# Reordering of the Strassen–Winograd product sequence for the MLP (the FIRST1 and FIRST2 lists)

A Trainium2 kernel in Tile, reviewed for correctness before it was run.

## The reference

~~~python
import jax, jax.numpy as jnp
from jax import lax
import numpy as np
D_MODEL = 1024
BATCH = 1
SEQ = 128
DEPTH = 1
DEC_BATCH = 1
DEC_SEQ = 512
PAST_LEN = 128
GRID_W = 64
HEAD_DIM = 64
A_HEADS = 8
A_KV_HEADS = 2
B_HEADS = 8
A_WIDTH = A_HEADS * HEAD_DIM
A_KV_WIDTH = A_KV_HEADS * HEAD_DIM
B_WIDTH = B_HEADS * HEAD_DIM
D_FF = 4 * D_MODEL
WIN_H = 8
WIN_W = 16
Q_BLOCK = 128
ROPE_BASE = 10000.0
ROPE_PAIRS = HEAD_DIM // 4
RMS_EPS = 1e-6
N_MOD = 6
IN_SPLITS = (A_WIDTH, A_KV_WIDTH, A_KV_WIDTH, B_WIDTH, B_WIDTH, B_WIDTH, D_MODEL, D_MODEL)
IN_WIDTH = sum(IN_SPLITS)
SPLIT_POINTS = tuple(int(i) for i in np.cumsum(IN_SPLITS)[:-1])
NEG_INF = -1e30
kernel_name = 'hybrid_dit_gqa_natten_prefix_step'
def _rmsnorm(x, g):
    xf = x.astype(jnp.float32)
    inv = lax.rsqrt(jnp.mean(xf * xf, axis=-1, keepdims=True) + RMS_EPS)
    return (xf * inv).astype(x.dtype) * g
def _modulation(cvec, w_mod, b_mod):
    m = jax.nn.silu(cvec) @ w_mod + b_mod
    return jnp.split(m[:, None, :], N_MOD, axis=-1)
def _axial_rope_tables(t):
    pos = jnp.arange(t, dtype=jnp.int32)
    row = (pos // GRID_W).astype(jnp.float32)
    col = (pos % GRID_W).astype(jnp.float32)
    inv = ROPE_BASE ** (-jnp.arange(ROPE_PAIRS, dtype=jnp.float32) / ROPE_PAIRS)
    ang_r = row[:, None] * inv
    ang_c = col[:, None] * inv
    return jnp.cos(ang_r), jnp.sin(ang_r), jnp.cos(ang_c), jnp.sin(ang_c)
def _rot(x, cos, sin):
    cos = cos[None, :, None, :].astype(x.dtype)
    sin = sin[None, :, None, :].astype(x.dtype)
    x1, x2 = x[..., :ROPE_PAIRS], x[..., ROPE_PAIRS:]
    return jnp.concatenate([x1 * cos - x2 * sin, x1 * sin + x2 * cos], axis=-1)
def _axial_rope(x, tables):
    cr, sr, cc, sc = tables
    half = HEAD_DIM // 2
    return jnp.concatenate([_rot(x[..., :half], cr, sr), _rot(x[..., half:], cc, sc)], axis=-1)
def _block_attention(q, k, v):
    b, t, h, dh = q.shape
    kv = k.shape[2]
    rep = h // kv
    nb = t // Q_BLOCK
    qb = q.reshape(b, nb, Q_BLOCK, kv, rep, dh).transpose(1, 0, 2, 3, 4, 5)
    scale = dh ** -0.5
    def one(qblk):
        s = jnp.einsum('bqgrd,bkgd->bgrqk', qblk, k).astype(jnp.float32) * scale
        p = jax.nn.softmax(s, axis=-1).astype(v.dtype)
        return jnp.einsum('bgrqk,bkgd->bqgrd', p, v)
    o = lax.map(one, qb)
    return o.transpose(1, 0, 2, 3, 4, 5).reshape(b, t, h * dh)
def _neighbourhood_attention(q, k, v, ctx_k, ctx_v, rel_bias):
    b, t, h, dh = q.shape
    rows = t // GRID_W
    wh = min(WIN_H, rows)
    ww = WIN_W
    scale = dh ** -0.5
    qg = q.reshape(b, rows, GRID_W, h, dh)
    kg = k.reshape(b, rows, GRID_W, h, dh)
    vg = v.reshape(b, rows, GRID_W, h, dh)
    col = jnp.arange(GRID_W, dtype=jnp.int32)
    cstart = jnp.clip(col - ww // 2, 0, GRID_W - ww)
    col_mask = (col[None, :] >= cstart[:, None]) & (col[None, :] < cstart[:, None] + ww)
    dc_idx = jnp.clip(col[None, :] - col[:, None] + WIN_W - 1, 0, 2 * WIN_W - 2)
    n_loc = wh * GRID_W
    def row_block(r):
        rs = jnp.clip(r - wh // 2, 0, rows - wh)
        kr = lax.dynamic_slice_in_dim(kg, rs, wh, axis=1)
        vr = lax.dynamic_slice_in_dim(vg, rs, wh, axis=1)
        qr = lax.dynamic_index_in_dim(qg, r, axis=1, keepdims=False)
        s_loc = jnp.einsum('bqhd,bnkhd->bhqnk', qr, kr).astype(jnp.float32) * scale
        dr_idx = rs + jnp.arange(wh, dtype=jnp.int32) - r + WIN_H - 1
        bias = rel_bias[:, dr_idx[None, :, None], dc_idx[:, None, :]].astype(jnp.float32)
        s_loc = jnp.where(col_mask[:, None, :], s_loc + bias[None], NEG_INF).reshape(b, h, GRID_W, n_loc)
        s_ctx = jnp.einsum('bqhd,bkhd->bhqk', qr, ctx_k).astype(jnp.float32) * scale
        p = jax.nn.softmax(jnp.concatenate([s_loc, s_ctx], axis=-1), axis=-1).astype(v.dtype)
        o = jnp.einsum('bhqn,bnhd->bqhd', p[..., :n_loc], vr.reshape(b, n_loc, h, dh))
        return o + jnp.einsum('bhqk,bkhd->bqhd', p[..., n_loc:], ctx_v)
    o = lax.map(row_block, jnp.arange(rows, dtype=jnp.int32))
    return o.transpose(1, 0, 2, 3, 4).reshape(b, t, h * dh)
def _mixer_inputs(h, w_in, q_norm_g, k_norm_g):
    b, t, _ = h.shape
    aq, ak, av, bq, bk, bv, ga, gb = jnp.split(h @ w_in, SPLIT_POINTS, axis=-1)
    aq = _rmsnorm(aq.reshape(b, t, A_HEADS, HEAD_DIM), q_norm_g)
    ak = _rmsnorm(ak.reshape(b, t, A_KV_HEADS, HEAD_DIM), k_norm_g)
    av = av.reshape(b, t, A_KV_HEADS, HEAD_DIM)
    bq = bq.reshape(b, t, B_HEADS, HEAD_DIM)
    bk = bk.reshape(b, t, B_HEADS, HEAD_DIM)
    bv = bv.reshape(b, t, B_HEADS, HEAD_DIM)
    return aq, ak, av, bq, bk, bv, ga, gb
def _merge(a_o, b_o, ga, gb, w_br_a, w_br_b, w_out):
    m = jax.nn.sigmoid(ga) * (a_o @ w_br_a) + jax.nn.sigmoid(gb) * (b_o @ w_br_b)
    return m @ w_out
def _mlp(h, w_mlp_in, w_mlp_out):
    return jnp.square(jax.nn.relu(h @ w_mlp_in)) @ w_mlp_out
def _context_layer(x, c_ctx, lp):
    (w_mod, b_mod, n1, n2, w_in, qg, kg, nat_bias, w_br_a, w_br_b, w_out, w1, w2) = lp
    sh1, sc1, g1, sh2, sc2, g2 = _modulation(c_ctx[None, :], w_mod, b_mod)
    h = _rmsnorm(x, n1) * (1 + sc1) + sh1
    aq, ak, av, bq, bk, bv, ga, gb = _mixer_inputs(h, w_in, qg, kg)
    a_o = _block_attention(aq, ak, av)
    b_o = _block_attention(bq, bk, bv)
    x = x + g1 * _merge(a_o, b_o, ga, gb, w_br_a, w_br_b, w_out)
    h2 = _rmsnorm(x, n2) * (1 + sc2) + sh2
    x = x + g2 * _mlp(h2, w1, w2)
    return x, (ak, av, bk, bv)
def _latent_layer(x, c, ctx_ak, ctx_av, ctx_bk, ctx_bv, lp):
    (w_mod, b_mod, n1, n2, w_in, qg, kg, nat_bias, w_br_a, w_br_b, w_out, w1, w2) = lp
    t = x.shape[1]
    sh1, sc1, g1, sh2, sc2, g2 = _modulation(c, w_mod, b_mod)
    h = _rmsnorm(x, n1) * (1 + sc1) + sh1
    aq, ak, av, bq, bk, bv, ga, gb = _mixer_inputs(h, w_in, qg, kg)
    tables = _axial_rope_tables(t)
    aq = _axial_rope(aq, tables)
    ak = _axial_rope(ak, tables)
    a_o = _block_attention(aq, jnp.concatenate([ctx_ak, ak], axis=1), jnp.concatenate([ctx_av, av], axis=1))
    b_o = _neighbourhood_attention(bq, bk, bv, ctx_bk, ctx_bv, nat_bias)
    x = x + g1 * _merge(a_o, b_o, ga, gb, w_br_a, w_br_b, w_out)
    h2 = _rmsnorm(x, n2) * (1 + sc2) + sh2
    return x + g2 * _mlp(h2, w1, w2)
def setup_inputs(seed: int = 0) -> dict:
    key = jax.random.key(seed)
    ks = jax.random.split(key, 24)
    nrm = jax.random.normal
    f32 = jnp.float32
    d = D_MODEL
    return {
        'x_prompt': nrm(ks[0], (BATCH, SEQ, d), f32),
        'x_sample': nrm(ks[1], (DEC_BATCH, DEC_SEQ, d), f32),
        'cache_a_k': nrm(ks[2], (DEC_BATCH, DEPTH, PAST_LEN, A_KV_HEADS, HEAD_DIM), f32),
        'cache_a_v': nrm(ks[3], (DEC_BATCH, DEPTH, PAST_LEN, A_KV_HEADS, HEAD_DIM), f32),
        'cache_b_k': nrm(ks[4], (DEC_BATCH, DEPTH, PAST_LEN, B_HEADS, HEAD_DIM), f32),
        'cache_b_v': nrm(ks[5], (DEC_BATCH, DEPTH, PAST_LEN, B_HEADS, HEAD_DIM), f32),
        'c': nrm(ks[6], (DEC_BATCH, d), f32),
        'c_ctx': nrm(ks[7], (d,), f32),
        'w_mod': nrm(ks[8], (DEPTH, d, N_MOD * d), f32) * (0.5 * d ** -0.5),
        'b_mod': nrm(ks[9], (DEPTH, N_MOD * d), f32) * 0.01,
        'norm1_g': 1.0 + 0.01 * nrm(ks[10], (DEPTH, d), f32),
        'norm2_g': 1.0 + 0.01 * nrm(ks[11], (DEPTH, d), f32),
        'w_in': nrm(ks[12], (DEPTH, d, IN_WIDTH), f32) * d ** -0.5,
        'q_norm_g': 1.0 + 0.01 * nrm(ks[13], (DEPTH, HEAD_DIM), f32),
        'k_norm_g': 1.0 + 0.01 * nrm(ks[14], (DEPTH, HEAD_DIM), f32),
        'nat_bias': nrm(ks[15], (DEPTH, B_HEADS, 2 * WIN_H - 1, 2 * WIN_W - 1), f32) * 0.1,
        'w_br_a': nrm(ks[16], (DEPTH, A_WIDTH, d), f32) * A_WIDTH ** -0.5,
        'w_br_b': nrm(ks[17], (DEPTH, B_WIDTH, d), f32) * B_WIDTH ** -0.5,
        'w_out': nrm(ks[18], (DEPTH, d, d), f32) * d ** -0.5,
        'w_mlp_in': nrm(ks[19], (DEPTH, d, D_FF), f32) * d ** -0.5,
        'w_mlp_out': nrm(ks[20], (DEPTH, D_FF, d), f32) * D_FF ** -0.5,
        'final_norm_g': 1.0 + 0.01 * nrm(ks[21], (d,), f32),
    }
def reference(x_prompt, x_sample, cache_a_k, cache_a_v, cache_b_k, cache_b_v, c, c_ctx,
              w_mod, b_mod, norm1_g, norm2_g, w_in, q_norm_g, k_norm_g, nat_bias,
              w_br_a, w_br_b, w_out, w_mlp_in, w_mlp_out, final_norm_g):
    xp = x_prompt
    xs = x_sample
    ak_l, av_l, bk_l, bv_l = [], [], [], []
    for l in range(DEPTH):
        lp = (w_mod[l], b_mod[l], norm1_g[l], norm2_g[l], w_in[l], q_norm_g[l], k_norm_g[l],
              nat_bias[l], w_br_a[l], w_br_b[l], w_out[l], w_mlp_in[l], w_mlp_out[l])
        xp, (ak, av, bk, bv) = _context_layer(xp, c_ctx, lp)
        ak_l.append(ak)
        av_l.append(av)
        bk_l.append(bk)
        bv_l.append(bv)
        xs = _latent_layer(xs, c, cache_a_k[:, l], cache_a_v[:, l], cache_b_k[:, l], cache_b_v[:, l], lp)
    y_prompt = _rmsnorm(xp, final_norm_g)
    y_sample = _rmsnorm(xs, final_norm_g)
    new_a_k = jnp.stack(ak_l, axis=1)
    new_a_v = jnp.stack(av_l, axis=1)
    new_b_k = jnp.stack(bk_l, axis=1)
    new_b_v = jnp.stack(bv_l, axis=1)
    return (y_prompt, y_sample, new_a_k, new_a_v, new_b_k, new_b_v)
_drawn_inputs = setup_inputs
def setup_inputs(seed=0):
    import zlib
    import numpy as np
    out = dict(_drawn_inputs(seed))
    spreads = {}
    factors = {'cache_a_k': 8.0,
     'cache_a_v': 8.0,
     'cache_b_k': 5.364,
     'cache_b_v': 4.339,
     'b_mod': 3.775,
     'norm1_g': 6.096,
     'norm2_g': 8.0,
     'q_norm_g': 8.0,
     'k_norm_g': 5.818,
     'nat_bias': 8.0,
     'final_norm_g': 5.519}
    for name, (base, spread) in spreads.items():
        noise = np.random.default_rng([zlib.crc32(name.encode()), seed]).standard_normal(out[name].shape)
        drawn = base * np.exp(spread * noise) if base else spread * noise
        out[name] = __import__('jax').numpy.asarray(drawn.astype(out[name].dtype))
    for name, factor in factors.items():
        out[name] = (out[name] * factor).astype(out[name].dtype)
    return out
~~~

## The kernel before

This version passed the check below.

Parts that the change does not touch are left out, as marked.

~~~python
import math
from contextlib import ExitStack
import numpy as np
import concourse.bass as bass
import concourse.tile as tile
from concourse import mybir
from concourse._compat import with_exitstack
F32 = mybir.dt.float32
F32R = mybir.dt.float32r
AF = mybir.ActivationFunctionType
OP = mybir.AluOpType
AX = mybir.AxisListType
P = 128
NT = 640
HT = 320
KT = 8
EPS = 1e-6
FIRST = (4, 0, 5)
AFILL = (21, 29, 1, 10, 2, 6, 3, 14, 22)
BFILL = (30, 11, 7, 15, 12, 8, 16, 13, 9, 17)
GATES = (21, 29, 22, 30)
STEP = {"pa": 2100, "pp": 2500}
UNIT = 440
WPO = 4
WP1 = 0
KPOOL = 0
QPOOL = 1
QB = 1
QO = 0
QD = 0
QG = 1
QM = 1
LASTO = (0, 2, 1)
NG = 2
MCOST = 1500
LAG = (0, 4)
MAN = (0,)
NSMALL = 348
QP = 2
Q0P = 0
RL = 1
OU = 1800
MG = 2
W2P = 2
WARM = (15, 3, 2, 5, 0, 0, 3)
NMS = 9
W0P = 0
WAH = (4, 6)
NST = 3
NB = 4
NU = 6
NR = 5
BLKPOOL = (("A12", "A22"), ())
AUTO = (0, 0)
LAG3 = 5
POW = 0
SQP = 0
LOTAIL = tuple(("S4", n) for n in range(4))
NSUM = (1, 2)
TP = 4
TQ = 2
P3 = 8
GPV = 1
LOACC = (("in", 21, 22), ("in", 29, 30), ("in", 20, 23), ("in", 25, 26), ("in", 28, 34), ("br", 0, 8))
FINP = ()
HALVES = (slice(0, HT), slice(HT, NT))
@with_exitstack
def trunk_layer(ctx: ExitStack, tc: tile.TileContext, xT, small_in, wmodA, wmodB, tabs, cacheK, cacheV, bias,
                w_in, w_br, w_out, w1, w2, yT, akT, avT, bkT, bvT):
    nc = tc.nc
    PE, ACT, DVE = nc.tensor, nc.scalar, nc.vector
    MISC = nc.gpsimd
    DQ = (nc.gpsimd, nc.sync, nc.scalar)
    cst = ctx.enter_context(tc.tile_pool(name="cst", bufs=1))
    sp = ctx.enter_context(tc.tile_pool(name="sp", bufs=1))
    wp = ctx.enter_context(tc.tile_pool(name="wp", bufs=1))
    hp_ = ctx.enter_context(tc.tile_pool(name="hp", bufs=1))
    banks = ExitStack()
    ctx.callback(banks.close)
    BANKS = {"pp": {"g": 2, "s": 3, "t": 2, "o": 1}, "pa": {"S": 2, "t": 2, "o": 1, "g": 1}}
    psum = {}
    def open_banks(kind, name):
        banks.close()
        psum["p"] = banks.enter_context(tc.tile_pool(name=name, bufs=1, space=bass.MemoryType.PSUM, reuse_waits="tile"))
# ... lines 85 to 89 left out
    def open_phase(name, nu):
        phase.close()
        cur["p"] = phase.enter_context(tc.tile_pool(name=name, bufs=1, reuse_waits="tile"))
        cur["nu"] = nu
        return cur["p"]
    def u(name, dt=F32):
        return cur["p"].tile([P, NT], dt, tag="u", bufs=cur["nu"], name=name)
    def h_pair(name):
        return tuple(hp_.tile([P, NT], F32R, tag="h", bufs=16, name=name + x) for x in "hl")
    def o_tile(name, dt=F32):
        return hp_.tile([P, NT], dt, tag="o", bufs=9, name=name)
    def v_tile(name):
        return cur["v"].tile([P, NT], F32R, tag="v", bufs=16, name=name)
    def tt_tile(name):
        return cur["p"].tile([P, NT], F32R, tag="tt", bufs=12, name=name)
    def small(name, n=2, bufs=24):
        return sp.tile([P, n], F32, tag=f"s{n}", bufs=bufs, name=name)
    def ps_(tag, name):
        return psum["p"].tile([P, 512], F32, tag=tag, bufs=psum["n"][tag], name=name)
    def ps_g():
        return ps_("g", "pg")
    def ps_2():
        return psum["p"].tile([P, 2, 512], F32, tag="S", bufs=2, name="pss")
# ... lines 113 to 122 left out
    pk = cst.tile([P, NSMALL], F32, name="pk")
# ... lines 124 to 128 left out
    ones = cst.tile([P, P], F32, name="ones")
    DVE.memset(ones, 1.0 / 1024.0)
    eps = cst.tile([P, 1], F32, name="eps")
    DVE.memset(eps, EPS)
    qg = cst.tile([P, 1], F32, name="qg")
    DVE.tensor_scalar(qg, qk_g[:, 0:1], 0.125, None, op0=OP.mult)
    MS, W0S = {}, {}
    def mod_load(f, qs=range(2)):
        for q in qs:
            st = p0.tile([P, 1024], F32, tag="ms", bufs=NMS, name="ms")
            nc.sync.dma_start(st, wmodA[f, :, q * 1024:(q + 1) * 1024])
            MS[f, q] = st
    def w0_load(q):
        for n in FIRST:
            W0S[n, q] = p0.tile([P, 256], F32, tag="ws", bufs=6, name="ws")
            nc.sync.dma_start(W0S[n, q], w_in[n][:, q * 256:(q + 1) * 256])
    xs = []
    def x_load(i):
        x = p0.tile([P, 2, NT], F32, tag="x2", bufs=4, name=f"x{i}")
# ... lines 148 to 156 left out
    sc_e = cst.tile([P, KT, 2], F32, name="sc_e")
    dr = ctx.enter_context(tc.tile_pool(name="dr", bufs=1, space=bass.MemoryType.DRAM))
    silu = dr.tile([2, KT, P], F32, name="silu")
    b1 = cst.tile([P, 48], F32, name="b1")
# ... lines 161 to 194 left out
    class Weights:
# ... lines 196 to 201 left out
        def feed(self):
            while self.nd < len(self.order) and self.busy < NST:
                key, src = self.order[self.nd]
                self.st[key] = st = wp.tile([P, KT, P], F32, tag="st", bufs=NST, name="wst")
# ... lines 206 to 208 left out
        def conv(self):
# ... lines 210 to 213 left out
            if key in EXTRA:
                self.extra = True
                hi, lo = (dp.tile([P, KT, P], F32R, tag="w4" + x, bufs=1, name="w4") for x in "hl")
            else:
                hi, lo = (wp.tile([P, KT, P], F32R, tag="w" + x, bufs=3, name="w" + x) for x in "hl")
# ... lines 219 to 253 left out
    OPS = []
    WPOOLSET = {("out", n) for n in range(WPO, KT)} | {("w1", n) for n in range(WP1)}
    EXTRA = {("out", 4), ("w1", 0)}
    LOSET = {(x, n) for x, a, b in LOACC for n in range(a, b) if x != "in" or n not in GATES[2:]}
    W = Weights()
# ... lines 259 to 272 left out
    SEGS = {0: ((slice(0, P), 0), (slice(P, HT), 1)), 1: ((slice(HT, NT), 1),),
# ... lines 274 to 290 left out
    W0 = [tuple(p0.tile([P, KT, P], F32R, tag="w0", bufs=6, name="w0") for _ in "hl") for _ in FIRST]
# ... lines 292 to 302 left out
    def mod_rows(f, eng=ACT):
        rows[f] = p0.tile([P, 256], F32, tag="mrow", bufs=2, name="mrow")
# ... lines 305 to 359 left out
    def silu_rows():
        t, r = p0.tile([P, 16], F32, name="silu_c"), p0.tile([P, P], F32, name="silu_r")
# ... lines 362 to 443 left out
    spill = [dr.tile([P, NT], F32, name=f"gate{n}") for n in GATES]
    cos, sin = (kp.tile([P, 512], F32, name=x) for x in ("cos", "sin"))
    nc.sync.dma_start(cos, tabs[0])
    nc.sync.dma_start(sin, tabs[1])
    cv = kp.tile([P, NT], F32, name="cv")
    nc.sync.dma_start(cv, cacheV)
    SHUF = [(i + 16) % 32 for i in range(32)]
    def r_(name, dt=F32):
        return kp.tile([P, 512], dt, tag="r", bufs=NR, name=name)
    def rf(name):
        return kp.tile([P, 512], F32, tag="rf", bufs=2, name=name)
    def qs_tile():
        return kp.tile([P, NT], F32R, tag="qs", bufs=6, name="qs")
    def kt_tile(name):
        return kp.tile([P, 896], F32R, tag="k", bufs=8, name=name)
# ... lines 459 to 489 left out
    def kr_tile():
        return kp.tile([P, 896], F32, tag="kr", bufs=1, name="kr")
# ... lines 492 to 507 left out
    def v_stack(raw, cvp, bank=ps_x):
        v = kp.tile([P, 6 * 256], F32R, tag="V", bufs=2, name="vst")
# ... lines 510 to 533 left out
    SUMS, RC = {}, {}
# ... lines 535 to 595 left out
    BQ = ((P, 320, 1, 320), (192, 384, 0, 0), (448, 384, 0, P), (576, 320, 1, 0))
    BP = (320, 0, 0, 0)
    KROWS = (((0, 192, 0), (192, HT, 320)), ((HT, 576, 448), (576, NT, 832)))
    VROWS = (((0, P, 0), (P, HT, 192)), ((HT, 576, 384), (576, NT, P)))
    BG = (((5, 0, (64, 0, 256, 128)),), ((2, 0, (192, 128)), (3, 1, (256, 0))), ((4, 2, (128, 0)), (1, None, ())))
    EDGE = [tuple(kp.tile([P, 256], F32R, name=f"e{x}{i}") for x in "hl") for i in range(2)]
# ... lines 602 to 604 left out
    class HeadB:
# ... lines 606 to 610 left out
        def prefetch(self):
            self.bt = [kp.tile([P, NT], F32, tag="bt", bufs=4, name="bt") for _ in range(2)]
# ... lines 613 to 714 left out
    AQ, BQS, BK, BV = {}, {}, {}, {}
    after = []
    AO = [None] * 4
    BO = [None] * 4
# ... lines 719 to 829 left out
    F = Filler()
# ... lines 831 to 846 left out
    AK = k_stack(k_split(kraw, NT + P), 1, NT + P, (DQ[1],) * 2)
# ... lines 848 to 913 left out
    cur["v"] = v_pool.enter_context(tc.tile_pool(name="v", bufs=1, side="right", reuse_waits="tile"))
    mod_pool = ExitStack()
    ctx.callback(mod_pool.close)
    dp = mod_pool.enter_context(tc.tile_pool(name="mods", bufs=1, reuse_waits="tile"))
    parts = cst.tile([P, 2, 32, 2], F32, name="parts")
    mods = parts[:, 0]
    MODS = [*range(8), *(8 * i + f for f in range(KT) for i in (1, 2)), *range(24, 32)]
# ... lines 921 to 927 left out
            DVE.tensor_mul(m, m, wide(gn[:, 1, n0 - 16:n1 - 16]))
        else:
            DVE.tensor_add(m, m, wide(bm[:, 16 + n0:16 + n1]))
    def late_mods():
        cb = [tt_tile("cb") for _ in range(4)]
        for i in range(2):
            for q in range(2):
                MISC.dma_start(r32(cb[2 * q + i][:, :512]),
                               silu[i, 4 * q:4 * q + 4].rearrange("k p -> (k p)").partition_broadcast(P))
        for n in MODS:
            st = dp.tile([P, 1024], F32, tag="ms", bufs=3, name="wmt")
            DQ[QM].dma_start(st, wmodB[n])
            for q in range(2):
                for i in range(2):
                    t = dp.tile([P, 512], F32, tag="mt", bufs=2, name="mt")
                    DVE.scalar_tensor_tensor(t, st[:, q * 512:(q + 1) * 512], 1.0, r32(cb[2 * q + i][:, :512]), op0=OP.mult,
                                             op1=OP.mult, accum_out=parts[:, q, n, i:i + 1])
                if q == 0:
                    yield
            if n in (7, 31):
                mods_done(n - 7, n + 1)
            elif 16 <= n < 24 and n % MG == MG - 1:
                mods_done(n - 8 - MG + 1, n - 8 + 1)
                mods_done(n - MG + 1, n + 1)
            yield
    lm = late_mods()
    lm_n = [0, 0]
    def mod_step(n=1):
        for _ in range(min(n, 64 - lm_n[0])):
            next(lm)
            lm_n[0] += 1
    def mod_pace(used, pe=3220):
        lm_n[1] = min(lm_n[1] + pe - used, 4000)
        while lm_n[1] > 0 and lm_n[0] < 64:
            mod_step()
            lm_n[1] -= MCOST
    def mod(chunk, f):
        return mods[:, 8 * chunk + f]
    def sigmoid(ps, s=None):
        s = s or u("sg")
        ACT.activation(s[:, :HT], ps, AF.Exp, scale=-1.0)
        ACT.activation(s[:, :HT], s[:, :HT], AF.Ln, bias=1.0)
        ACT.activation(s[:, :HT], s[:, :HT], AF.Exp, scale=-1.0)
        return s
    class Units:
        n = 0
        def ps(self):
            self.n += 1
            return (ps_g, ps_s, ps_t, ps_s, ps_g, ps_s, ps_t)[self.n % 7]()[:, :HT]
    un = Units()
    manual = ExitStack()
    ctx.callback(manual.close)
    if MAN:
        manual.enter_context(tc.manual_schedule(engines={(DVE.engine, ACT.engine, PE.engine)[i] for i in MAN}))
    AOS, BOS = [], []
    for j in range(4):
        for src, dst in ((AO[j], AOS), (BO[j], BOS)):
            d = (tt_tile("osh"), o_tile("osl", F32R))
            split(d, src)
            dst.append(d)
    M = []
    for n in range(KT):
        wa, wb = (None if g in GATES else W.get("in", g) for g in (18 + n, 26 + n))
        wr = W.get("br", n)
        m = (v_tile("mh"), v_tile("ml"))
        sg = {}
        for i, w in enumerate((wa, wb)):
            for h in range(2):
                if w is None:
                    s = u("sg")
                    MISC.dma_start(s[:, :HT], spill[GATES.index(18 + 8 * i + n)][:, HALVES[h]])
                    sg[i, h] = sigmoid(s[:, :HT], s)
                    continue
                ps = un.ps()
                gemm(ps, w, H1, h)
                sg[i, h] = sigmoid(ps)
            if w is not None:
                W.done()
                for h in range(2):
                    mod_pace(650)
        for h in range(2):
            sl = HALVES[h]
            for i, src in enumerate((AOS, BOS)):
                ps = un.ps()
                gemm(ps, wr, src, h, range(4 * i, 4 * i + 4))
                DVE.tensor_mul(sg[i, h][:, :HT], ps, sg[i, h][:, :HT])
            DVE.tensor_add(sg[0, h][:, :HT], sg[0, h][:, :HT], sg[1, h][:, :HT])
            ACT.activation(m[0][:, sl], sg[0, h][:, :HT], AF.Copy)
            DVE.tensor_sub(m[1][:, sl], sg[0, h][:, :HT], r32(m[0][:, sl]))
            mod_pace(2600 if n < KT - 1 else 5000)
        W.done()
        M.append(m)
    mod_step(16 - lm_n[0])
    def order(n, tail):
        a = [(i, h) for i in range(n - tail) for h in range(2)]
        return a + [(i, h) for h in range(2) for i in range(n - tail, n)]
    side = []
    def unit(w, x, h):
        ps = un.ps()
        flush_later()
        for k in range(KT):
            gemm_k(ps, w, x, h, k, k, k == 0, k == KT - 1)
            if k == 3 and side:
                side.pop(0)()
        if side:
            side.pop(0)()
        return ps
    def units(todo, x, late):
        bank = [un.ps() for _ in todo]
        for ks in (range(late), range(late, KT)):
            for ps, (w, h) in zip(bank, todo):
                for k in ks:
                    gemm_k(ps, w, x, h, k, k, k == 0, k == KT - 1)
                if side:
                    side.pop(0)()
        return bank
    def add_gated(n, ps, h, chunk):
        off = HALVES[h].start
        for sl, g in SEGS[h]:
            DVE.scalar_tensor_tensor(X1[n][:, sl], ps[:, sl.start - off:sl.stop - off], mod(chunk, n)[:, g:g + 1],
                                     X1[n][:, sl], op0=OP.mult, op1=OP.add)
    def norm_pieces(acc, last, rstd, h, apply):
        return [lambda: None] * LAG[h] + [lambda: rstd_half(acc, last, rstd, HALVES[h])] + [lambda f=f: apply(range(f, min(f + NG, KT)))
                                                     for f in range(0, KT, NG)]
    def norm2(fs, h):
        mod_step(16 + 4 * (fs.stop + -fs.stop % MG) - lm_n[0])
        modulate([(H2[f], X1[f], mod(2, f), mod(1, f)) for f in fs], rstd2, h)
    X1 = {}
    acc2, rstd2 = u("acc2"), u("rstd2")
    H2 = [h_pair(f"hh{f}") for f in range(KT)]
    Wt = {}
    for n, h in order(KT, 4):
        if n not in Wt:
            Wt[n] = W.get("out", n)
            X1[n] = o_tile(f"x1_{n}")
            nc.sync.dma_start(X1[n], xT[:, n, :])
        ps = unit(Wt[n], M, h)
        if h:
            W.done("out", n)
        add_gated(n, ps, h, 0)
        sq = sq_add(acc2, X1[n], n, HALVES[h])
        if n < KT - 4 or h == 0 and n < KT - 1:
            mod_pace(OU)
        elif n == KT - 1:
            side += norm_pieces(acc2, sq, rstd2, h, lambda fs, h=h: norm2(fs, h))
    def final(fs, sl):
        for f in fs:
            DVE.tensor_mul(X1[f][:, sl], X1[f][:, sl], rstd3[:, sl])
            (nc.sync, nc.scalar)[f % 2].dma_start(yT[:, f, sl], X1[f][:, sl])
    def relu2(dst, src, h):
        r, sl = u("rl"), HALVES[h]
        ACT.activation(r[:, :HT], src, AF.Relu)
        if RL:
            ACT.activation(r[:, :HT], r[:, :HT], AF.Square)
            ACT.activation(dst[0][:, sl], r[:, :HT], AF.Copy)
        else:
            ACT.activation(dst[0][:, sl], r[:, :HT], AF.Square)
        def rest():
            if not RL:
                DVE.tensor_mul(r[:, :HT], r[:, :HT], r[:, :HT])
            DVE.tensor_sub(dst[1][:, sl], r[:, :HT], r32(dst[0][:, sl]))
        flush_later(posts)
        posts.append(rest)
    T = [{}, {}, {}]
    L0, L1 = slice(0, HT), slice(HT, NT)
    def t_pieces(k):
        raw = {}
        def cut(dst, src, sl0, sl1):
            ACT.activation(dst[0][:, sl0], src, AF.Copy)
            later.append(lambda: DVE.tensor_sub(dst[1][:, sl1], src, r32(dst[0][:, sl0])))
        def p0():
            if k == 2:
                mod_step(64 - lm_n[0])
            for i in range(3):
                T[i][k] = tt_tile(f"t{i + 1}_{k}")
            for i in range(2):
                raw[i] = u("hr")
                DVE.tensor_add(raw[i], r32(H2[k + 4 * i][0]), r32(H2[k + 4 * i][1]))
            raw[2] = u("t12")
            DVE.tensor_sub(raw[2][:, L0], raw[0][:, L1], raw[0][:, L0])
            cut((T[0][k], T[0][k]), raw[2][:, L0], L0, L1)
        def p1():
            DVE.tensor_sub(raw[2][:, L1], raw[1][:, L1], raw[2][:, L0])
            cut((T[1][k], T[1][k]), raw[2][:, L1], L0, L1)
        def p2():
            DVE.tensor_sub(raw[0][:, L0], raw[1][:, L1], raw[0][:, L1])
            cut((T[2][k], T[2][k]), raw[0][:, L0], L0, L1)
        def p2b():
            t4[k] = tp2.get()
            DVE.tensor_sub(t4[k], raw[1][:, L0], raw[2][:, L1])
        def p3():
            cut(H2[k], t4[k], L1, L1)
            for t in H2[k + 4]:
                ACT.activation(t[:, L1], r32(t[:, L1]), AF.Copy, scale=-1.0)
        return [p0, p1, p2, p2b, p3]
    def natural(k0, sl):
        return lambda k: (H2[k0 + k][0][:, sl], H2[k0 + k][1][:, sl])
    def formed(i):
        return lambda k: (T[i - 1][k][:, L0], T[i - 1][k][:, L1])
    FIRST1 = [("A11", 0), ("A22", 0), ("S3", 0), ("S3", 1), ("A22", 1), ("A12", 0), ("A11", 1), ("S2", 0), ("A12", 1),
              ("S1", 0), ("S2", 1), ("S3", 2), ("S4", 0), ("A22", 2), ("S1", 1), ("A11", 2), ("S4", 1), ("A12", 2),
              ("S2", 2), ("S3", 3), ("S1", 2), ("A22", 3), ("A11", 3), ("S4", 2), ("A12", 3), ("S2", 3)]
    FIRST0 = [("A11", 0), ("A11", 1), ("A11", 2), ("A12", 0), ("A12", 1), ("A11", 3), ("A12", 2), ("A12", 3)]
    FIRST2 = [("A11", 0), ("S1", 3, 1), ("A11", 1), ("S4", 3, 1), ("A12", 0), ("A12", 1),
              ("A11", 2), ("A11", 3), ("A12", 2), ("A12", 3)]
    def products():
        for c in range(4):
            for o, n in FIRST1 if c else ():
                yield 1, c, n, o
            for x in FIRST2 if c else FIRST0:
                yield (1 if len(x) > 2 else 2), c, x[1], x[0]
            for o in ("S3", "A22", "S2", "S1", "S4"):
                for n in range(4):
                    yield 2, c, n, o
    SEQ = list(products())
    class Operands:
        def __init__(self):
            self.st = {}
            self.loads = []
            for l, c, n, o in SEQ:
                k = (l, c, n, "A" if o in ("A11", "A12") else "B")
                if k not in self.loads:
                    self.loads.append(k)
            self.t = {}
            self.nl = self.nc = 0
            self.busy = {"A": 0, "B": 0}
        def src(self, l, c, n, e):
            return (w1[8 * c + 2 * n + e] if l == 1 else w2[c, 2 * n + e]).rearrange("p (k n) -> p k n", k=KT)
        def feed(self):
            while self.nl < len(self.loads):
                l, c, n, x = self.loads[self.nl]
                if x == "A":
                    if W.nd < len(W.order) or W.busy + self.busy["A"] >= NST:
                        return
                    t = wp.tile([P, KT, P], F32, tag="st", bufs=NST, name="wst")
                else:
                    if not bp or self.busy["B"] >= NB:
                        return
                    t = bp[0].tile([P, KT, P], F32, tag="sb", bufs=NB, name="wsb")
                nc.sync.dma_start(t, self.src(l, c, n, x == "B"))
                self.st[l, c, n, x] = t
                if x == "B":
                    nc.gpsimd.dma_start(t[:, 0:4], self.src(l, c, n, 0)[:, 0:4], accum_op=OP.add)
                self.busy[x] += 1
                self.nl += 1
        def free(self, *k):
            del self.st[k]
            self.busy[k[3]] -= 1
        def conv(self):
            self.feed()
            l, c, n, o = SEQ[self.nc]
            k = (l, c, n, "A" if o in ("A11", "A12") else "B")
            t = self.st[k]
            t = t[:, 0:4] if o in ("A11", "S3", "S2", "S4") else t[:, 4:8]
            w = wp.tile([P, KT, P], F32R, tag="w" + "hl"[self.nc % 2], bufs=3, name="wb")
            ACT.activation(w[:, 0:4], t, AF.Copy)
            if (l, c) == (2, 3) and (o, n) in LOTAIL:
                ACT.activation(w[:, 4:8], t, AF.Copy, scale=-1.0)
                nc.gpsimd.dma_start(w[:, 4:8], t.bitcast(F32R), accum_op=OP.add)
            else:
                (nc.gpsimd if o in BLKPOOL[l - 1] else DVE).tensor_sub(w[:, 4:8], t, r32(w[:, 0:4]))
            if o in ("S3", "S2", "A22"):
                e, half = {"S3": (1, 1), "S2": (0, 1), "A22": (1, 0)}[o]
                nc.gpsimd.dma_start(t, self.src(l, c, n, e)[:, 4 * half:4 * half + 4], accum_op=OP.add)
            elif o in ("A12", "S4"):
                self.free(*k)
            self.t[SEQ[self.nc]] = w
            W.live += 1
            self.nc += 1
            self.feed()
        def ahead(self):
            self.feed()
            while self.nc < len(SEQ) and W.live < 6 and (SEQ[self.nc][0], *SEQ[self.nc][1:3],
                                                         "A" if SEQ[self.nc][3] in ("A11", "A12") else "B") in self.st:
                self.conv()
        def get(self, x):
            while x not in self.t:
                self.conv()
            return self.t.pop(x)
    bp, pp8 = [], []
    def bank():
        return pp8[0].tile([P, 512], F32, tag="b", bufs=8, name="b")[:, :HT]
    class Temps:
        def __init__(self):
            self.spare = []
        def get(self):
            if not self.spare:
                t = u("tp")
                self.spare += [t[:, L0], t[:, L1]]
            return self.spare.pop(0)
    class Pair:
        pass
    tp1, tp2 = Temps(), Temps()
    pairs, HID, OPD = {}, {}, {}
    XOF = {"A11": "B11", "A12": "B21", "S3": "T3", "S2": "T2", "A22": "T4", "S1": "T1", "S4": "N22"}
    XN = {"A11": natural(0, L0), "A12": natural(4, L0), "S3": formed(3), "S2": formed(2), "A22": natural(0, L1),
          "S1": formed(1), "S4": natural(4, L1)}
    def opd(c, name):
        if (c, name) not in OPD:
            OPD[c, name] = (bp[0].tile([P, 8, HT], F32R, tag="op3", bufs=1, name="op") if len(OPD) % 3 == 2 else
                            m.tile([P, 8, HT], F32R, tag="op", bufs=2, name="op"))
        return OPD[c, name]
    def hid_raw(c, b):
        if (c, b) not in HID:
            HID[c, b] = m.tile([P, 4, HT], F32, tag=f"hid{b}", bufs=1, name=f"hid{b}")
        return HID[c, b]
    def operand(c, name, ks=slice(0, 4)):
        t, src = opd(c, name), hid_raw(c, {"B11": 11, "B21": 21, "T4": 21, "N22": 22}.get(name, 12))[:, ks]
        hi, lo = t[:, ks], t[:, 4 + ks.start:4 + ks.stop]
        if name == "N22":
            ACT.activation(hi, src, AF.Copy, scale=-1.0)
            DVE.scalar_tensor_tensor(lo, src, -1.0, r32(hi), op0=OP.mult, op1=OP.subtract)
        else:
            ACT.activation(hi, src, AF.Copy)
            DVE.tensor_sub(lo, src, r32(hi))
    def t_raw(c, name, ks=slice(0, 4)):
        b11, b12, b21, b22 = (hid_raw(c, b)[:, ks] for b in (11, 12, 21, 22))
        if name == "T3":
            DVE.tensor_sub(b12, b22, b12)
        elif name == "T2":
            DVE.tensor_add(b12, b12, b11)
        elif name == "T4":
            DVE.tensor_sub(b21, b21, b12)
        else:
            DVE.tensor_sub(b12, b22, b12)
    def relu2r(dst, src):
        ACT.activation(dst, src, AF.Relu)
        ACT.activation(dst, dst, AF.Square)
    def layer1(c, n, o, b, p):
        if o == "A11":
            p.pv, p.w, p.x = tp1.get(), tp1.get(), tp2.get()
            ACT.activation(p.pv, b, AF.Copy)
        if o == "A12":
            relu2r(hid_raw(c, 11)[:, n], b)
        if o in ("A11", "S3") and hasattr(p, "bA11") and hasattr(p, "bS3"):
            DVE.tensor_add(p.w, p.pv, p.bS3)
            if hasattr(p, "bA22"):
                DVE.tensor_sub(p.x, p.bA22, p.w)
        if o == "S2":
            DVE.tensor_add(p.x, p.x, b)
            relu2r(hid_raw(c, 21)[:, n], p.x)
        if o == "S1":
            DVE.tensor_sub(p.w, b, p.w)
            relu2r(hid_raw(c, 22)[:, n], p.w)
        if o == "S4":
            DVE.tensor_sub(p.pv, p.pv, b)
            relu2r(hid_raw(c, 12)[:, n], p.pv)
    def gate_half(i, src, h, g=None):
        g = (mods if g is None else g)[:, 24 + i]
        off = HALVES[h].start
        for sl, j in SEGS[h]:
            DVE.scalar_tensor_tensor(X1[i][:, sl], src[:, sl.start - off:sl.stop - off], g[:, j:j + 1],
                                     X1[i][:, sl], op0=OP.mult, op1=OP.add)
    nrm = {0: [], 1: []}
    direct = {0: [], 1: []}
    def done_half(i, h):
        x, first_, last_ = X1[i][:, HALVES[h]], not nrm[h], len(nrm[h]) == KT - 1
        if first_:
            nrm[h].append(tt_tile("acc3"))
        else:
            nrm[h].append(None)
        acc = r32(nrm[h][0][:, L0])
        q = acc if first_ else r32(tt_tile("sq3")[:, L0])
        ACT.activation(q, x, AF.Square)
        if len(nrm[h]) > KT - NSUM[h]:
            direct[h].append(q)
        elif not first_:
            (nc.gpsimd if SQP else DVE).tensor_add(acc, acc, q)
        ACT.activation(x, x, AF.Copy, scale=gn[:, 2, i:i + 1])
        if last_:
            rs = r32(tt_tile("rstd3")[:, L0])
            def norm():
                b = bank()
                for k, a in enumerate([acc] + direct[h]):
                    PE.matmul(b, ones, a, start=k == 0, stop=k == NSUM[h])
                if POW:
                    DVE.tensor_scalar(rs, b, EPS, -0.5, op0=OP.add, op1=OP.pow)
                else:
                    ACT.activation(rs, b, AF.Ln, bias=eps)
                    ACT.activation(rs, rs, AF.Exp, scale=-0.5)
            def final(f):
                y = X1[f][:, HALVES[h]]
                (DVE if h or f not in FINP else nc.gpsimd).tensor_mul(y, y, rs)
                (nc.sync, nc.scalar)[f % 2].dma_start(yT[:, f, HALVES[h]], y)
            side.extend([lambda: None] * (0 if h else LAG3) + [norm] + [lambda f=f: final(f) for f in range(KT)])
    WS = [None] * 4
    def fold(n):
        for h in range(2):
            gate_half(2 * n + 1, WS[n], h, neg)
    def layer2(c, n, o, b, p):
        if c < 3:
            if o == "A11":
                WS[n] = tp1.get()
                ACT.activation(WS[n], b, AF.Copy)
                gate_half(2 * n, WS[n] if GPV else b, 1)
            elif o == "S3":
                DVE.tensor_add(WS[n], WS[n], b)
            else:
                e, h = {"A12": (0, 0), "A22": (1, 0), "S2": (1, 0), "S1": (1, 1), "S4": (0, 1)}[o]
                gate_half(2 * n + e, b, h, neg if o == "S4" else None)
            return
        if o == "A11":
            p.pv = tp1.get()
            ACT.activation(p.pv, b, AF.Copy)
            gate_half(2 * n, b, 1)
        if o == "A12":
            gate_half(2 * n, b, 0)
            done_half(2 * n, 0)
        if o == "S3":
            DVE.tensor_add(p.pv, p.pv, b)
        if o == "A22":
            p.x = tp2.get()
            DVE.tensor_sub(p.x, b, p.pv)
            gate_half(2 * n + 1, p.pv, 1, neg)
        if o == "S2":
            DVE.tensor_add(p.x, p.x, b)
            gate_half(2 * n + 1, p.x, 0)
            done_half(2 * n + 1, 0)
        if o == "S1":
            gate_half(2 * n + 1, b, 1)
            done_half(2 * n + 1, 1)
        if o == "S4":
            gate_half(2 * n, b, 1, neg)
            done_half(2 * n, 1)
    OPS.append(Operands())
    v_pool.close()
    m = ctx.enter_context(tc.tile_pool(name="ops", bufs=1, side="right", reuse_waits="tile"))
    neg = parts[:, 1]
    def pairs_pool():
        mod_pool.close()
        bp.append(ctx.enter_context(tc.tile_pool(name="pairs", bufs=1, reuse_waits="tile")))
# ... lines 1359 to 1392 left out
    pp8.append(ctx.enter_context(tc.tile_pool(name="pp8", bufs=1, space=bass.MemoryType.PSUM, reuse_waits="tile")))
    side += [lambda: None] * P3 + [p for k in range(4) for p in t_pieces(k)[TP:] + [lambda: None]]
    OPS[0].ahead()
    for x in SEQ:
# ... lines 1397 to 1403 left out
        p = pairs.setdefault((l, c, n), Pair())
        whole = {"A12": "A11", "S1": "S2", "S4": "S2"}.get(o)
        b = getattr(p, "b" + whole) if whole else bank()
        setattr(p, "b" + o, b)
        for k in range(4):
            xh, xl = xk(k)
            PE.matmul(b, w[:, k], xh, start=not whole and k == 0, stop=False, skip_group_check=True)
            PE.matmul(b, w[:, k], xl, start=False, stop=False, skip_group_check=True)
            PE.matmul(b, w[:, 4 + k], xh, start=False, stop=o not in ("A11", "S2", "S1") and k == 3, skip_group_check=True)
        (layer1 if l == 1 else layer2)(c, n, o, b, p)
        W.live -= 1
        if l == 1 and o in ("A12", "S2") and n > 1:
            operand(c, "B11" if o == "A12" else "B21", slice(0, 3) if n == 2 else slice(3, 4))
        if l == 1 and o == "S2":
            fold(n)
        if l == 1 and o == "S4" and n > 1:
            t_raw(c, "T3", slice(0, 3) if n == 2 else slice(3, 4))
        if l == 2:
            if (o, n) == ("A11", 2):
                operand(c, "T3")
                t_raw(c, "T2")
                t_raw(c, "T4")
            if (o, n) == ("A11", 3):
                operand(c, "T4")
            if (o, n) == ("A12", 3):
                operand(c, "T2")
                t_raw(c, "T1")
            if (o, n) == ("S3", 3):
                operand(c, "T1")
            if (o, n) == ("S2", 3):
                operand(c, "N22")
        OPS[0].ahead()
# ... lines 1436 to 1440 left out
def _tiles(w, n0, n1):
    K = w.shape[0]
# ... lines 1443 to 1455 left out
def _bias_index():
    MASK, ZERO = 15 * 31, 15 * 31 + 1
# ... lines 1458 to 1468 left out
def _host(i):
# ... lines 1470 to 1481 left out
    qkg = np.stack([np.tile(a["q_norm_g"][0], 2), np.tile(a["k_norm_g"][0], 2)], axis=1)
# ... lines 1483 to 1493 left out
    nb = np.concatenate([nb, np.tile(np.array([[-1e30, 0.0]], f), (8, 1))], axis=1)
# ... lines 1495 to 1504 left out
_OUTS = dict(yT=(P, KT, NT), akT=(P, P), avT=(P, P), bkT=(4, P, P), bvT=(4, P, P))
def kernel(**inputs):
# ... lines 1507 to 1510 left out
    args = [nc.dram_tensor(k, v.shape, mybir.dt.from_np(v.dtype), kind="ExternalInput").ap() for k, v in arrays.items()]
    args += [nc.dram_tensor(k, s, F32, kind="ExternalOutput").ap() for k, s in _OUTS.items()]
# ... lines 1513 to 1525 left out
~~~

## The change

Apart from chunk 0 of the first layer, the two MLP layers are evaluated as blocked seven-product Winograd multiplications, and `FIRST1` and `FIRST2` fix the order in which the products they list are traced. The change moves some S1, S2, S4 and A22 products so that dependent products, which share a PSUM bank or a weight tile updated in place, stand further apart. TensorE should then wait less for the vector and scalar work between them. The set of products, the arithmetic and all buffers stay as they were.

~~~diff
--- before.py
+++ after.py
@@ -1124,12 +1124,12 @@
         return lambda k: (H2[k0 + k][0][:, sl], H2[k0 + k][1][:, sl])
     def formed(i):
         return lambda k: (T[i - 1][k][:, L0], T[i - 1][k][:, L1])
     FIRST1 = [("A11", 0), ("A22", 0), ("S3", 0), ("S3", 1), ("A22", 1), ("A12", 0), ("A11", 1), ("S2", 0), ("A12", 1),
-              ("S1", 0), ("S2", 1), ("S3", 2), ("S4", 0), ("A22", 2), ("S1", 1), ("A11", 2), ("S4", 1), ("A12", 2),
-              ("S2", 2), ("S3", 3), ("S1", 2), ("A22", 3), ("A11", 3), ("S4", 2), ("A12", 3), ("S2", 3)]
+              ("S2", 1), ("S1", 0), ("S3", 2), ("A22", 2), ("S4", 0), ("S1", 1), ("A11", 2), ("S4", 1), ("A12", 2),
+              ("S2", 2), ("S3", 3), ("A22", 3), ("A11", 3), ("S1", 2), ("A12", 3), ("S2", 3), ("S4", 2)]
     FIRST0 = [("A11", 0), ("A11", 1), ("A11", 2), ("A12", 0), ("A12", 1), ("A11", 3), ("A12", 2), ("A12", 3)]
-    FIRST2 = [("A11", 0), ("S1", 3, 1), ("A11", 1), ("S4", 3, 1), ("A12", 0), ("A12", 1),
+    FIRST2 = [("A11", 0), ("S1", 3, 1), ("A11", 1), ("A12", 0), ("S4", 3, 1), ("A12", 1),
               ("A11", 2), ("A11", 3), ("A12", 2), ("A12", 3)]
     def products():
         for c in range(4):
             for o, n in FIRST1 if c else ():
~~~

## The check

The check is the build for the chip, then a run in the instruction-level simulator with its race detector on. The run must end, and the outputs must be finite and agree with the reference within bounds. The ways it can end:

A. it passes
B. a data race: two accesses to the same memory (SBUF, PSUM or DRAM) that nothing orders, a PSUM bank conflict among them
C. a semaphore race: a wait that different increments can meet, or an increment or clear that is not ordered with a wait and can change what the wait sees
D. deadlock or hang: instructions wait on each other for ever, whether the build finds the cycle, the simulator stops, or the run times out
E. NaN or inf turns up in an output or on the way
F. wrong values: finite, but they differ from the reference by more than the check allows
G. a read of memory that was never written or still holds another tile's data, or an access out of bounds
H. the build refuses the kernel: no space, an operand or instruction that the hardware rules do not allow, or a check of the builder such as low-precision accumulation
I. the chip stops the program with an error

## The review, before the run

Only two lists change, so the question is which ordering rules the consumers rely on.

**Completeness.** `FIRST1` still holds 26 distinct pairs: seven each for n = 0, 1, 2, and five for n = 3. S1 and S4 for n = 3 come from `FIRST2`, which still has ten entries.

**Shared banks.** `whole = {"A12": "A11", "S1": "S2", "S4": "S2"}` needs A11 before A12, and S2, then S1, then S4. S1 reads S2+S1 and S4 reads the sum of all three, so swapping S1 and S4 would give wrong values.
- n=0: S2, S1, S4 stand at positions 7, 10, 13.
- n=1: positions 9, 14, 16.
- n=2: positions 18, 22, 25.
- n=3: S2 at 24, then S1 and S4 at positions 1 and 4 of `FIRST2`.

Only the first product of a bank has `start`, and each open group owns a whole bank. The bit clearing described in the Trainium skill's page "PSUM — Partial Sum Buffer" therefore cannot touch another group.

**The pair rule in `layer1`.** `p.x` is formed only when o is A11 or S3, and only if `hasattr(p, "bA22")`. A22 must therefore precede the later of A11 and S3. The orders are A11, A22, S3 for n=0 and S3, A22, A11 for n=1, 2, 3. This is the least forgiving rule, and it holds.

**Weight tiles changed in place.** `conv` accumulates into `t` after S3, S2 and A22, and frees it at S4. This needs S3 < S2 < S4 and A22 < S1 < S4, which holds for every n.

First uses give the load order A0, B0, B1, A1, B2, A2, B3, A3, as before. At most four B tiles are live (`NB = 4`). A tiles stay within `NST = 3`, because A12 0 is converted before A3 is needed. Layer 2's B tiles are needed only after S4 3 has freed the last of layer 1's, so `self.st[k]` always finds its key.

**Converted weights.** Tags alternate by `self.nc % 2`, use follows SEQ, and `W.live < 6` leaves three per tag.

**PSUM slots (8).** The fullest layer-1 point is now after A22 2: S2_0, S2_1, S3_2, A22_2, four banks. A11 3 also reaches four. `FIRST2` holds at most three before S4 3 releases S2_3.

**The `u` temporaries.** The peak is at A11 1: two WS tiles, two pv/w tiles and one x tile, five in all. The old order has the same peak at the same place. After S2 1 it falls to three, and A11 2 and A11 3 bring it to four. S4 2 now ends its pv/w tile later, but before layer 2's A11 0 takes a new one. The new order brings no new circular wait.

**Hidden blocks.** `t_raw(c, "T3", slice(0, 3))` at S4 2 needs S1 0–2 and S4 0–2, all traced by then. The B11 slices at A12 2 and 3 and the B21 slices at S2 2 and 3 still follow the lower n. S2 3 precedes layer 2's A12 0. S4 3 still precedes layer 2's (A11, 2), which consumes T3 and overwrites hid12 and hid21. `opd` tiles are created in the same order, so the `op`/`op3` rotation is unchanged.

**`fold` and `WS`.** fold(3) at S2 3 runs before the next A11 0 replaces `WS[0]`. Updates to each `X1` tile keep their order.

**Final norm, c = 3.** A12 0 now runs before S4 3, so `done_half` takes an `acc3` tile of tag `tt` earlier. T2 and T3 were last read in `FIRST1`, and T1 is last read by S1 3 at position 1. S4 reads `natural(4, L1)`, not `tt`. Slots are free, and half 0 of `X1[0]` is final after A12 0.

**Races.** All these tiles belong to pools, and the change adds no access outside dependency tracking.

The place deserving the least trust is slot pressure around A11 1 and the delayed S4 2, because the phase's `nu` value is in left-out code. The unchanged peak closes that suspicion.

Chances: A 94%, B 1%, C 0.5%, D 1.5%, E 0.5%, F 1.5%, G 0.5%, H 0.4%, I 0.1%.

Forecast: A.

## The result

The version passed the check. It also gave the right result on a Trainium2 chip.

## An earlier try

An earlier version of this change read memory that it had not written, or went out of bounds:

~~~text
RuntimeError: Attempt to read data for sbuf tensor tp_7828 (id: 1169) accessed memory that's potentially conflicting with
  - tp_6994 (line 96, id: 1102)
~~~

From that version to this one:

~~~diff
--- before.py
+++ after.py
@@ -1120,19 +1120,19 @@
             for t in H2[k + 4]:
                 ACT.activation(t[:, L1], r32(t[:, L1]), AF.Copy, scale=-1.0)
         return [p0, p1, p2, p2b, p3]
     def natural(k0, sl):
         return lambda k: (H2[k0 + k][0][:, sl], H2[k0 + k][1][:, sl])
     def formed(i):
         return lambda k: (T[i - 1][k][:, L0], T[i - 1][k][:, L1])
     FIRST1 = [("A11", 0), ("A22", 0), ("S3", 0), ("S3", 1), ("A22", 1), ("A12", 0), ("A11", 1), ("S2", 0), ("A12", 1),
               ("S2", 1), ("S1", 0), ("S3", 2), ("A22", 2), ("S4", 0), ("S1", 1), ("A11", 2), ("S4", 1), ("A12", 2),
-              ("S2", 2), ("S3", 3), ("A11", 3), ("S1", 2), ("A22", 3), ("A12", 3), ("S2", 3), ("S4", 2)]
+              ("S2", 2), ("S3", 3), ("A22", 3), ("A11", 3), ("S1", 2), ("A12", 3), ("S2", 3), ("S4", 2)]
     FIRST0 = [("A11", 0), ("A11", 1), ("A11", 2), ("A12", 0), ("A12", 1), ("A11", 3), ("A12", 2), ("A12", 3)]
     FIRST2 = [("A11", 0), ("S1", 3, 1), ("A11", 1), ("A12", 0), ("S4", 3, 1), ("A12", 1),
               ("A11", 2), ("A11", 3), ("A12", 2), ("A12", 3)]
     def products():
         for c in range(4):
             for o, n in FIRST1 if c else ():
                 yield 1, c, n, o
             for x in FIRST2 if c else FIRST0:
                 yield (1 if len(x) > 2 else 2), c, x[1], x[0]
~~~

## Why

The change alters only the order in `FIRST1` and `FIRST2`, so everything rests on the ordering rules the consumers carry. The earlier try shows the one that was broken.

**The temporary `p.x`.** In `layer1`, the branch `if o == "A11"` takes `p.pv, p.w, p.x` and writes only `p.pv`. When both A11 and S3 have been traced, `p.w` is formed. `p.x` is formed in that same step only under `if hasattr(p, "bA22")`. A22 has no branch of its own in `layer1`, so an A22 that comes after both A11 and S3 never fills `p.x`. S2 then runs `DVE.tensor_add(p.x, p.x, b)` on a half tile that nothing has written since it was taken.

The earlier try had the run S3 3, A11 3, S1 2, A22 3. For n=3, A22 was last of the three, and the simulator stopped on a read of a `tp` tile whose memory conflicted with an earlier `tp` tile. `p.x` is the one `tp` half that this order leaves unwritten before its first read. The final version moves only `("A22", 3)`, to just before `("A11", 3)`, and passes. For n=0 the order is A11, A22, S3. For n=1, 2 and 3 it is S3, A22, A11. A22 is never last.

**Shared banks.** `whole = {"A12": "A11", "S1": "S2", "S4": "S2"}` makes S2, S1 and S4 add into one bank, and A11 and A12 into another. S1 must see S2+S1, and S4 the sum of all three. Counting from zero, S2, S1 and S4 stand at 7, 10, 13 for n=0, at 9, 14, 16 for n=1 and at 18, 22, 25 for n=2. For n=3, S2 stands at 24, and S1 and S4 at 1 and 4 of `FIRST2`. A product placed before the one that owns its bank would find no `bS2` or `bA11` attribute when the kernel is traced (not run).

**Weight tiles.** `conv` adds into a half of `t` after S3, S2 and A22, and `self.free(*k)` runs at S4. S3, S2, S4 use the first half and A22, S1 the second. The order S3, S2, S4 and A22, S1, S4 holds for each n. The earlier try kept these rules and the bank rules too, which points to the `p.x` rule as the cause. An S1 after its own S4 would look up a deleted key in `self.st` (not run).

**Temporaries.** `Temps` gives out half tiles. At A11 1 the live tiles are two for `WS`, two for pv/w and one for x, as before the change. `fold(1)` at S2 1 and S4 0 come before A11 2 takes its tile. A11 2 and A11 3 therefore bring the count to four.

**Hidden blocks.** S4 2 is now the last entry of `FIRST1`. It starts `t_raw(c, "T3", slice(0, 3))`, and S1 0–2 and S4 0–1 are all earlier. S4 3 moved one place later in `FIRST2`, yet still precedes `(A11, 2)`, where `operand(c, "T3")` reads the block. With S4 3 after that point, `operand` would read column 3 before it was formed (not run).

**The last chunk.** A12 0 now precedes S4 3, so `done_half` asks for a `tt` tile one product earlier. S4 reads `natural(4, L1)`, and the last `formed` reader, S1 3, is already past. A slot is therefore not held by the waiting product.

The evidence does not settle how much slack remains in the left-out code, such as the value of `nu`. It does not show whether the new order is faster. The error text names tiles, not the instruction or the chunk, so the link to S2 3 is a reading of the code and of the one-line difference.

## On a chip

The accumulating DMAs in `conv` rely on finding their bytes undisturbed; the Trainium skill's page "DMA: Bandwidth & Descriptors" states that nothing holds the destination between the read and the write, so the completion wait must do it. This version was also right on a Trainium2 chip, and the new order adds no access outside Tile's tracking, as the code shows.

## The review in hindsight

The forecast was right. The deciding step was "A22 must therefore precede the later of A11 and S3", checked for each n; that is exactly the rule the earlier try broke at n=3.

Two flaws are real but did not matter. The review called this rule "the least forgiving" and then gave least trust to "slot pressure around A11 1 and the delayed S4 2", where its own count showed an unchanged peak. It also wrote that "swapping S1 and S4 would give wrong values". `conv` frees the weight tile at S4, so S1 of the same n would first miss its key in `self.st`, before any value was computed.

## What to carry to other kernels

When only a sequence list is reordered, list for each consumer which earlier items it tests for, and check every index of the list separately. A branch guarded by `hasattr` that skips silently deserves the first look: if the late item has no branch of its own to make up the work, a temporary can still be unwritten when a later item reads it. Bank and weight-tile order can all hold while such a rule is broken, as the earlier try showed.
